# A change to a kernel

A Trainium2 kernel in raw Bass. Each change is traced through the code before it is run; then its result is given, and at the end why.

## The inputs

From the reference program:

~~~python
D_MODEL = 1024
BATCH = 1
SEQ = 512
DEPTH = 2
N_A_LAYERS = DEPTH // 2
N_B_LAYERS = DEPTH - N_A_LAYERS
D_SSM = D_MODEL
SSM_GROUP = 16
N_GROUPS = D_SSM // SSM_GROUP
STATE = 64
N_HEADS = 16
HEAD_DIM = 64
D_ATT = N_HEADS * HEAD_DIM
D_FF = 2816
CONV_W = 3
Q_BLOCK = 128
EPS = 1e-6
DT_MIN = 1e-3
DT_MAX = 1e-1
CTX_LEN = 256
GRID_W = 64
ROPE_BASE = 10000.0
GQA_HEADS = 8
GQA_KV_HEADS = 2
GQA_HEAD_DIM = 64
MLA_HEADS = 8
MLA_Q_RANK = 256
MLA_KV_RANK = 128
MLA_NOPE_DIM = 64
MLA_ROPE_DIM = 32
MLA_V_DIM = 64
ATTN_WIDTH = GQA_HEADS * GQA_HEAD_DIM + MLA_HEADS * MLA_V_DIM
ATTN_SPLITS = (GQA_HEADS * GQA_HEAD_DIM, GQA_KV_HEADS * GQA_HEAD_DIM, GQA_KV_HEADS * GQA_HEAD_DIM,
               MLA_Q_RANK, MLA_KV_RANK, MLA_ROPE_DIM, ATTN_WIDTH)
ATTN_IN = (GQA_HEADS + 2 * GQA_KV_HEADS) * GQA_HEAD_DIM + MLA_Q_RANK + MLA_KV_RANK + MLA_ROPE_DIM + ATTN_WIDTH
HY_WIDTH = D_MODEL
HY_ORDER = 2
HY_SHORT = 3
HY_BANDS = 16
HY_EMB = 1 + 2 * HY_BANDS
HY_FFN = 64
def setup_inputs(seed=0):
    out = dict(first_inputs(seed))
    for name, value in second_inputs(seed + 1).items():
        if name != "x":
            out[name + "_2"] = value
    return out
def setup_inputs(seed=0):
    import zlib
    import numpy as np
    out = dict(_drawn_inputs(seed))
    spreads = {}
    factors = {'norm_mix': 5.403,
     'norm_ffn': 2.794,
     'norm_kv': 5.363,
     'norm_final': 2.871,
     'ssm_a_re': 8.0,
     'ssm_b_re': 3.208,
     'ssm_b_im': 3.172,
     'ssm_c_re': 3.218,
     'ssm_c_im': 3.164,
     'ffn_conv_b': 8.0,
     'ctx_2': 3.129,
     'ada_b_2': 4.483,
     'norm_w_2': 4.952,
     'attn_q_norm_2': 8.0,
     'attn_k_norm_2': 8.0,
     'mla_q_norm_2': 8.0,
     'mla_kv_norm_2': 8.0,
     'hy_conv_b_2': 21.495,
     'hy_ffn_b1_2': 4.393,
     'hy_ffn_b2_2': 3.472,
     'hy_freq_2': 8.0}
    for name, (base, spread) in spreads.items():
        noise = np.random.default_rng([zlib.crc32(name.encode()), seed]).standard_normal(out[name].shape)
        drawn = base * np.exp(spread * noise) if base else spread * noise
        out[name] = __import__('jax').numpy.asarray(drawn.astype(out[name].dtype))
    for name, factor in factors.items():
        out[name] = (out[name] * factor).astype(out[name].dtype)
    return out
~~~

## The kernel

This version passes the check below. Parts that the changes do not touch are left out, as marked.

~~~python
from contextlib import ExitStack
import numpy as np
import concourse.bass as bass
from concourse import mybir
ALU = mybir.AluOpType
ACT = mybir.ActivationFunctionType
AX = mybir.AxisListType
F32 = mybir.dt.float32
F32R = mybir.dt.float32r
P = 128
D = 1024
KT = D // P
# ... lines 13 to 24 left out
PANEL = 8 * 256
SLOTS = 4
# ... lines 27 to 38 left out
for _name, _w in (("mix0", 8), ("mix1", 8), ("ffn0", 8), ("ffn1", 8), ("kv", 8), ("final", 8), ("nw0", 8),
# ... lines 40 to 44 left out
NCOLS = _n
MATS = {n: i for i, n in enumerate(("ident", "ones", "negtri", "negones", "blk", "rope", "later"))}
def build(nc, A, out):
    ctx = ExitStack()
    with ctx:
# ... lines 50 to 53 left out
        X = sb("X", KT * L)[:, :].rearrange("p (k t) -> p k t", k=KT)
        mats = sb("mats", len(MATS) * P)
        cols = sb("cols", NCOLS)
# ... lines 57 to 62 left out
        with nc.sbuf_tensor("Hb", [P, KT * L], F32) as Hb, nc.sbuf_tensor("ring", [P, SLOTS * PANEL], F32) as ring, \
                nc.sbuf_tensor("big", [P, BIG], F32) as big:
            pass
        with nc.sbuf_tensor("h_hi", [P, KT * L], F32R) as h_hi, nc.sbuf_tensor("raw", [P, 4 * HALF], F32) as raw, \
                nc.sbuf_tensor("h_lo", [P, KT * L], F32R) as h_lo, nc.sbuf_tensor("f_hi", [P, FT * L], F32R) as f_hi, \
                nc.sbuf_tensor("f_lo", [P, FT * L], F32R) as f_lo, nc.sbuf_tensor("w_hi", [P, 2 * HALF], F32R) as w_hi, \
                nc.sbuf_tensor("w_lo", [P, 2 * HALF], F32R) as w_lo, \
                nc.sbuf_tensor("ffn_buf", [P, BIG - 2 * FT * L - 4 * HALF], F32) as ffn_buf:
            pass
        with nc.sbuf_tensor("fore", [P, KT * L + SLOTS * PANEL + 26624], F32), \
                nc.sbuf_tensor("tail", [P, BIG - 26624], F32R) as tail:
            pass
        ctx.enter_context(nc.sbuf_tensor("rest", [P, KT * L + SLOTS * PANEL + BIG], F32))
        H = Hb[:, :].rearrange("p (k t) -> p k t", k=KT)
# ... lines 77 to 80 left out
        def col(n, i=0, r=P):
            return cols[0:r, COLS[n] + i:COLS[n] + i + 1]
        bank_full = [sem(f"bank_full{b}") for b in range(8)]
        bank_free = [sem(f"bank_free{b}") for b in range(8)]
        slot_full = [sem(f"slot_full{s}") for s in range(SLOTS)]
        raw_full = [sem(f"raw_full{s}") for s in range(4)]
        S = {n: sem(n) for n in (
            "consts_in", "x_in0", "x_in1", "x_in2", "x_in3", "ssm_in", "sq_ready", "sq_used", "h_ready", "x_ready",
            "dve_step", "act_step", "pool_step", "ssm_par_act", "ba_ready", "pw_ready", "hid_one", "d_in", "ada_in0",
            "ada_in1", "w_hi", "w_lo", "w_read", "h_raw", "yt_hi", "h_hi", "h_lo", "gate_hi", "ada_step",
            "ada_sums", "masks_ready", "ca_ready", "bbz_ready", "x_states", "k_diag", "t_zero", "t_in0", "t_in_pool0", "t_in1", "t_in_pool1", "t_in2", "t_in_pool2", "t_in3", "t_in_pool3",
            "conv_base", "silu_ready", "ln_ready", "sp_raw", "cum_done", "s_lat",
            "rn_ready", "ctx_ready", "lat_scaled", "x_normed", "sq_sum",
            "ks_hi", "ks_both", "qs_hi", "qs_both", "qs_last",
            "q_split", "k_split", "q_both0", "q_both1", "q_both2", "q_both3", "k_both",
            "w3_in", "conv_done", "lo_done", "k_rest", "q_low",
            "v_read",
# ... lines 98 to 104 stand in the diff
        freed, filled, last_release, tile = [0] * 8, [0] * 8, [None] * 8, {}
        turn = [0]
        def take(pe, key, bank=None, n=1, release=None):
            if bank is None:
                bank = turn[0] % 8
                turn[0] += 1
            for r in {last_release[b] for b in range(bank, bank + n)} - {None}:
                pe.wait_ge(*r)
            filled[bank] += 1
            if release is None:
                freed[bank] += 1
                release = (bank_free[bank], freed[bank])
            for b in range(bank, bank + n):
                last_release[b] = release
            assert key not in tile, key
            tile[key] = (bank, filled[bank], release)
            return psum[:, bank:bank + n, :] if n > 1 else psum[:, bank, :]
# ... lines 122 to 124 left out
        def full(key):
            return bank_full[tile[key][0]], tile[key][1]
        def free(key):
            return tile[key][2]
        def fills(ins, key):
            ins.then_inc(bank_full[tile[key][0]], 1)
# ... lines 131 to 133 left out
        loads, occupant, loaded, ring_turn = [], [[] for _ in range(SLOTS)], [0] * SLOTS, [0]
        def panel(pe, src, kts, width=256):
            s = ring_turn[0] % slots_used[0]
            ring_turn[0] += 1
            loads.append([src, ring[:, s * PANEL:s * PANEL + kts * width], slot_full[s], occupant[s]])
            loaded[s] += 16
            pe.wait_ge(slot_full[s], loaded[s])
            return s, ring[:, s * PANEL:s * PANEL + kts * width].rearrange("p (k n) -> p k n", k=kts)
        def panel_done(s, after):
            occupant[s] = [after]
# ... lines 144 to 155 left out
        def half_panel(pe, src, kts):
            n = len(half_read)
            half_width.append(kts * P)
            after = raw_after[n % 4] if n - half_first[0] < 4 else [(S["w_lo"], n - 3)]
            loads.append([src, raw[:, (n % 4) * HALF:(n % 4) * HALF + kts * P], raw_full[n % 4], after])
# ... lines 161 to 167 left out
        def leave_halves(h_read):
# ... lines 169 to 171 left out
            ring_turn[0] = 0
# ... lines 173 to 199 left out
        AP = ring[:, 3 * PANEL:3 * PANEL + 2048].rearrange("p (a j r g) -> p a j r g", a=2, j=SIZE, r=2)
# ... lines 201 to 203 left out
        BBZ = ring[:, 2 * PANEL:3 * PANEL].rearrange("p (r g h) -> p r g h", r=2, g=GH)
# ... lines 205 to 221 left out
        SM = small[:, :].rearrange("p (a g) -> p a g", g=32)
# ... lines 223 to 274 left out
        WT = [Hb[:, 0:ZW], Hb[:, ZW:2 * ZW], Hb[:, 2 * ZW:3 * ZW], ring[:, 2 * PANEL:2 * PANEL + ZW]]
# ... lines 276 to 334 left out
        def norm_src(name):
# ... lines 336 to 349 left out
            return [X[:, k, :] for k in range(KT)], L, "ones", D
        R_RELEASE = {"final": ("x_normed", 8), "nw0": ("lat_scaled", 8), "ctx": ("ctx_ready", 8),
                     "final2": ("out_done", 8)}
        WIDE_NORMS = ("mix0", "ffn0", "kv", "ffn1", "ctx", "nw0", "nw1", "final2")
        SUMMED = {"ffn0": 8, "kv": 16, "ffn1": 24, "nw0": 40, "nw1": 58, "final2": 66}
        def sq_of(name, k):
            if name in ("mix0", "ffn0", "ffn1"):
# ... lines 357 to 384 left out
        def _(pe):
            n_sq = [0]
            nh = [0]
            def keep_clock(n, bank=None):
                b = turn[0] % 8 if bank is None else bank
# ... lines 390 to 393 left out
            def sum_product(o, w, v, first, last):
                for j in range(4):
                    i = pe.matmul(o[32 * j:32 * j + 32, 0:P], w, v[:, j * P:(j + 1) * P], start=first, stop=last,
                                  skip_group_check=True)
                return i
            def sums_before(name):
                o = take(pe, ("norm", name))
# ... lines 401 to 405 left out
            def sums_last(name):
# ... lines 407 to 409 left out
                fills(sum_product(ps(("norm", name)), w, sq_of(name, KT - 1), False, True), ("norm", name))
            def factor(name):
                def mid(t):
# ... lines 413 to 415 left out
                    if t == 1:
                        if name == "kv":
                            o = take(pe, ("rc", name))
                            pe.wait_ge(S["rn_ready"], WIDE_NORMS.index(name) + 1)
                            fills(pe.transpose(o[:, 0:P], rows_of(name), mat("ident")), ("rc", name))
                        spread(name)
                return mid
            def norm(name):
                src, n, m, _ = norm_src(name)
                o = take(pe, ("norm", name))
                for k in range(len(src)):
                    pe.wait_ge(S["sq_ready"], n_sq[0] + 1)
                    n_sq[0] += 1
                    if name in WIDE_NORMS:
                        for j in range(n // P):
                            i = pe.matmul(o[32 * j:32 * j + 32, 0:P], mat("ones")[:, 0:32],
                                          sq_of(name, k)[:, j * P:(j + 1) * P], start=k == 0, stop=k == len(src) - 1, skip_group_check=True)
                    else:
                        i = pe.matmul(o[:, 0:n], mat(m), sq[:, (k % 4) * L:(k % 4) * L + n], start=k == 0,
                                      stop=k == len(src) - 1)
                    if k < len(src) - 1 and name != "ctx":
                        i.then_inc(S["sq_used"], 1)
                fills(i, ("norm", name))
                if name in WIDE_NORMS and name not in ("mix0", "ctx", "nw1"):
                    spread(name)
            def spread(name):
                key, r, n = ("rb", name), R_RELEASE.get(name), norm_src(name)[1]
                keep_clock(3 if name == "final2" else 0)
                o = take(pe, key, release=r and (S[r[0]], r[1]))
# ... lines 445 to 449 left out
                fills(i, key)
            def x_release(base, m):
                return None if base is None else (S["x_ready"], base + m + 1)
            def lin(name, w, nb, src, kts=KT, wait=None, n=L, ms=2, x_base=None, beside=None):
                for p_ in range(nb):
                    s, wp = panel(pe, w[p_][:, :], kts)
                    for m in range(ms):
                        key = (name, ms * p_ + m)
                        o = take(pe, key, release=x_release(x_base, ms * p_ + m))
                        for k in range(kts):
                            if wait and p_ == 0 and m == 0:
                                wait(k)
                            i = pe.matmul(o[:, 0:n], wp[:, k, m * P:(m + 1) * P], src(k), start=k == 0,
                                          stop=k == kts - 1)
                        fills(i, key)
                        if beside:
                            beside(ms * p_ + m)
# ... lines 467 to 488 stand in the diff
                        fills(pe.transpose(o[:, 0:P], rows_of("mix0"), mat("ident")), ("rb", "mix0"))
                panel_done(s, full(key))
            nh[0] += 8
            for t in range(8):
                key = ("U", t)
                if t == 0:
                    for nb in range(4):
                        for jt in range(2):
                            pe.wait_ge(*free(("u", nb, jt)))
                o = take(pe, key, bank=t % 4)
# ... lines 499 to 503 left out
                fills(i, key)
            for t in range(16):
# ... lines 506 to 508 left out
                o = take(pe, key)
# ... lines 510 to 512 left out
                fills(i, key)
            for t in range(8):
                key = ("V", t)
                o = take(pe, key)
# ... lines 517 to 528 left out
                fills(i, key)
            for t in range(8):
                key = ("K", t)
                o = take(pe, key)
# ... lines 533 to 539 left out
                fills(i, key)
            tiles = [take(pe, ("Y", t)) for t in range(8)]
            for q in range(2):
                for gh in range(2):
                    pe.wait_ge(S[f"t_in{2 * q + gh}"], 64)
                    pe.wait_ge(S[f"t_in_pool{2 * q + gh}"], 64)
                    for t in range(4 * q, 4 * q + 4):
                        for g_ in range(4):
                            pe.matmul(tiles[t][gh * 64:gh * 64 + 64, g_ * P:(g_ + 1) * P], U[:, gh * GH + 4 * t + g_, :],
                                      T[:, gh, q, :, 4 * (t % 4) + g_, :], start=g_ == 0, stop=False, skip_group_check=True)
            pe.wait_ge(S["x_states"], 1)
            for t in range(8):
                for g_ in range(4):
                    gi = 4 * t + g_
                    for gh in range(2):
                        h0 = gh * 64
                        for r, ca in enumerate((CAR, CAI)):
                            i = pe.matmul(tiles[t][h0:h0 + 64, g_ * P:(g_ + 1) * P], XST[h0:h0 + 64, 0:64, r, gi],
                                          ca[h0:h0 + 64, gi, 1:9, :].rearrange("p j h -> p (j h)"),
                                          start=False, stop=r == 1, skip_group_check=True)
                fills(i, ("Y", t))
            for m in range(8):
                key = ("YT", m)
                h0, ci = (m // 4) * 64, m % 4
                o = take(pe, key)
# ... lines 565 to 570 left out
                fills(i, key)
            def lin_split(key_of, w, tiles, hi_wait, lo_wait, beside=None, x_base=None, h=(HHI, HLO), mid=None, row_last=False):
                h_of, l_of = [(lambda k, v=v: v[k] if isinstance(v, list) else v[:, k, :]) for v in h]
                for t in range(tiles):
                    key = key_of(t)
                    o = take(pe, key, release=x_release(x_base, t))
# ... lines 577 to 588 left out
                    fills(i, key)
                    half_read.append(full(key))
# ... lines 591 to 599 left out
            lags_at.append(len(loads) + 4)
            lin_split(lambda t: ("glu", t), A["ssm_w_glu"], 16, lambda k: pe.wait_ge(S["yt_hi"], k + 1),
                      lambda k: pe.wait_ge(*free(("YT", k))))
            def ada_turn(j):
                key = ("ada", j)
                o = take(pe, key)
# ... lines 606 to 608 left out
                fills(i, key)
            def ffn(l):
# ... lines 611 to 613 left out
                lin_split(lambda t: (f"up{l}", t), A[f"ffn_w_up{l}"], 2 * FT, h_hi_wait(f"ffn{l}"), h_lo_wait(f"ffn{l}"), beside,
                          h=H_PARTS[f"ffn{l}"], mid=factor(f"ffn{l}"), row_last=True)
                for m in range(KT):
                    key = (f"down{l}", m)
                    o = take(pe, key, release=x_release(8 + 16 * l, m))
                    for kc in range(3):
                        kn = min(KT, FT - KT * kc)
                        hi, lo = half_panel(pe, A[f"ffn_w_down{l}"][m][:, kc * HALF:kc * HALF + kn * P], kn)
# ... lines 622 to 628 left out
                        if kc < 2:
                            i.then_inc(S["w_read"], 1)
                            half_read.append((S["w_read"], 16 * l + 2 * m + kc + 1))
                        else:
                            fills(i, key)
                            half_read.append(full(key))
                    for j in ADA_DOWN[m - 1] if l == 0 and m else ():
                        ada_turn(j)
                    if m == 3 and l:
                        norm("ctx")
# ... lines 639 to 641 left out
            lin_split(lambda t: ("k", t), A["kv_k"], 8, h_hi_wait("kv"), h_lo_wait("kv"), h=H_PARTS["kv"],
                      mid=factor("kv"), row_last=True, beside=lambda t: ada_turn(ADA_UP + 7) if t == 1 else None)
            for c in range(2):
                tiles = [take(pe, ("v", c, t)) for t in range(4)]
                for q in range(4):
                    hi, lo = half_panel(pe, A["kv_v"][4 * c + q][:, :], KT)
                    hi, lo = (w.rearrange("p k n -> p (k n)").rearrange("p (k n) -> p k n", k=2) for w in (hi, lo))
                    for t in range(4):
# ... lines 650 to 654 left out
                        if q == 3:
                            fills(i, ("v", c, t))
                    if q < 3:
                        i.then_inc(S["v_read"], 1)
                        half_read.append((S["v_read"], 3 * c + q + 1))
                    else:
                        half_read.append(full(("v", c, 3)))
            lin_split(lambda t: ("q", t), A["attn_w_q"], 8, h_hi_wait("mix1"), h_lo_wait("mix1"),
# ... lines 663 to 665 left out
            def scores(h):
# ... lines 667 to 677 left out
                for i in (1, 3, 2, 0):
                    if i == 1:
                        take(pe, ("zA", h), bank=3 * (h % 2) + 1, n=2)
                    if i == 0:
                        take(pe, ("zB", h), bank=3 * (h % 2))
                    pe.matmul(zblk(o, i), KS[:, h, i * P:(i + 1) * P], Q_TWICE[h][:, i * P:L], start=i != 3, stop=False,
                              skip_group_check=True)
                    pe.matmul(zblk(o, i), K_ALONE[h % 2][i], Q_LOW[h // 2][:, i * P:L], start=False, stop=False,
                              skip_group_check=True)
                    m = pe.matmul(zblk(o, i)[:, 0:P], masks[:, 0, :], masks[:, 1, :], start=False, stop=False,
                                  skip_group_check=True)
                    if i == 2:
                        fills(m, ("zA", h))
                fills(m, ("zB", h))
            def cumulate(h):
# ... lines 693 to 696 left out
                def tri(i, sp):
                    return pe.matmul(zblk(o, i), NEGTRI, sp[:, ZAT[i]:ZAT[i] + L - P * i], start=False, stop=True,
                                     skip_group_check=True)
                def later(i, sp):
                    for j in range(i + 1, 4):
                        m = pe.matmul(zblk(o, i, P * (j - i)), NEGONES, sp[:, ZAT[j]:ZAT[j] + L - P * j], start=False,
                                      stop=True, skip_group_check=True)
# ... lines 704 to 715 left out
                m = pe.matmul(zblk(o, 0), NEGTRI, SPL[:, 0:L], start=False, stop=True, skip_group_check=True)
                m.then_inc(S["cum_done"], 1)
            def values(t, late):
# ... lines 719 to 723 left out
                o = ps(key) if late else take(pe, key, bank=6 + t % 2)
# ... lines 725 to 728 left out
                for i in (1, 2, 3) if late else (0,):
                    for h in (2 * t, 2 * t + 1):
                        r = 64 * (h % 2)
                        m = pe.matmul(o[r:r + 64, i * P:L], VT[:, i, h * HD:(h + 1) * HD],
                                      WT[h % 4][:, ZAT[i]:ZAT[i] + L - P * i], start=i == 0, stop=i == 3,
                                      skip_group_check=True)
                if late:
                    fills(m, key)
# ... lines 737 to 745 left out
            lin_split(lambda t: ("wo", t), A["attn_w_o"], 8, o_wait, o_wait, x_base=16, h=(LATE_HI, LATE_LO))
# ... lines 747 to 749 left out
            ring_turn[0] = 2
            kv_s, kvp = panel(pe, A["in_kv"][0][:, :], KT)
            ckv_s, ckvp = panel(pe, A["in_ckv"][0][:, :], KT, width=192)
            lat = lambda k: HA[:, k, LC:LA]
            ctx_k = lambda k: XC[:, k, :]
            def keys(what, seg, src, n):
                wp, c0, c1, r0 = {"ka": (kvp, 0, P, 0), "ckv": (ckvp, 0, P, 0), "kpe": (ckvp, P, 192, 64)}[what]
                o = take(pe, (what, seg))
                for k in range(KT):
                    i = pe.matmul(o[r0:r0 + c1 - c0, 0:n], wp[:, k, c0:c1], src(k), start=k == 0, stop=k == KT - 1)
                fills(i, (what, seg))
            def token_values(seg, src, n):
                o = take(pe, ("va", seg))
# ... lines 763 to 766 left out
                fills(i, ("va", seg))
# ... lines 768 to 779 left out
            norm(SMALL_NORMS[0])
            token_values(1, lat, L)
            norm(SMALL_NORMS[1])
            panel_done(kv_s, full(("va", 1)))
            lat_hi, lat_lo = (lambda k: pe.wait_ge(S["lat_hi"], k + 1)), (lambda k: pe.wait_ge(S["lat_lo"], k + 1))
            lin_split(lambda t: ("cq", t), A["in_cq"], 2, lat_hi, lat_lo, beside=lambda m: norm(SMALL_NORMS[2]) if m else None,
# ... lines 786 to 788 left out
            norm(SMALL_NORMS[3])
            keys("kpe", 1, lat, L)
            panel_done(ckv_s, full(("kpe", 1)))
            lin_split(lambda t: ("qa", t), A["in_q"], 4, lat_hi, lat_lo,
                      beside=lambda m: norm(SMALL_NORMS[4 + m // 2]) if m % 2 == 0 else None, h=(LAT_HI, LAT_LO))
            lin_split(lambda t: ("gate", t), A["in_gate"], 8, lat_hi, lat_lo,
                      beside=lambda m: norm(SMALL_NORMS[6 + m]) if m < 3 else None, h=(LAT_HI, LAT_LO))
# ... lines 796 to 798 left out
            for t in (4, 0, 1, 2, 3):
                key = ("rot", t)
                o = take(pe, key, bank=t)
                fills(pe.matmul(o, mat("rope"), QA[:, t, :] if t < 4 else KA2[:, LC:LA], start=True, stop=True), key)
            s, wp = panel(pe, A["mla_w_uq"][0][:, :], 2, width=1024)
            def queries(key, c, bank):
                o = take(pe, key, bank=bank)
                for k in range(2):
                    i = pe.matmul(o, wp[:, k, c * P:(c + 1) * P], CQ[:, k, :], start=k == 0, stop=k == 1)
                fills(i, key)
            for t in range(4):
                queries(("qm", t), t, bank=(5, 6, 7, 0)[t])
            for g in range(2):
                queries(("qpe", g), 4 + g, bank=(5, 7)[g])
                queries(("qturn", g), 6 + g, bank=(6, 4)[g])
            panel_done(s, full(("qturn", 1)))
            s, wp = panel(pe, A["mla_w_ukv"][0][:, :], 1, width=1024)
            for t in range(4):
                for seg, (a, b) in enumerate(((0, LC), (LC, LA))):
                    key = ("km", t, seg)
                    o = take(pe, key, bank=seg + 2 * (t % 2))
                    fills(pe.matmul(o[:, 0:b - a], wp[:, 0, t * P:(t + 1) * P], CKV[:, a:b], start=True, stop=True), key)
            for t in range(6):
                key = ("vm", t)
                o = take(pe, key, bank=t % 4)
                fills(pe.matmul(o, CKV[:, t * P:(t + 1) * P], wp[:, 0, 512:1024], start=True, stop=True), key)
            panel_done(s, full(key))
            def sm_scores(n):
                h, qt = sm_head(n)
                key = ("s", n)
                o = take(pe, key, bank=2 * (n % 2), n=2)
# ... lines 830 to 835 left out
                if n == 32:
                    pe.wait_ge(S["q_pe_in"], 128)
# ... lines 838 to 841 left out
                    pe.wait_ge(S["km_ready"], 8)
# ... lines 843 to 850 left out
                fills(i, key)
            def sm_turn(n):
                for c in range(2):
                    key = ("pt", n, c)
                    o = take(pe, key, bank=4 + c)
# ... lines 856 to 860 left out
                    fills(i, key)
            def sm_values(p_):
                t, q = p_ // 4, p_ % 2
                key = ("o2", p_ // 2)
                if q == 0:
                    take(pe, key, bank=6 + (p_ // 2) % 2)
# ... lines 867 to 874 left out
                for m in range(6):
                    for a in range(2):
                        h = 2 * t + a
                        v = VA[:, m, a * 64:a * 64 + 64] if h < 8 else VM[:, m, (h - 8) * 64:(h - 7) * 64]
                        pe.matmul(o[64 * a:64 * a + 64, q * P:(q + 1) * P], v, PT[(2 * p_ + a) % 4][:, m, :],
                                  start=m == 0, stop=m == 5, skip_group_check=True)
                for a in range(2):
                    pe.wait_ge(S["diag"], 2 * p_ + a + 1)
                    i = pe.matmul(o[64 * a:64 * a + 64, (2 + q) * P:(3 + q) * P], mat("ones")[:, 0:64],
                                  DIAG[:, (2 * p_ + a) % 8, :], start=True, stop=True, skip_group_check=True)
                if q:
                    fills(i, key)
# ... lines 887 to 895 left out
            def hidden(m):
# ... lines 897 to 899 left out
                o = take(pe, ("hid", i_))
                pe.wait_ge(*((S["hid_ready"], 1) if i_ else (S["hid_in"], 32)))
                w, h = (small[0:64, 64:128], HID[0][0:64, :]) if i_ else (small[0:33, 0:64], EMB[0:33, :])
                fills(pe.matmul(o[0:64, :], w, h, start=True, stop=True), ("hid", i_))
            enter_halves([full(("s", 39))])
            lin_split(lambda t: ("wo2", t), A["attn_w_out"], 8, lambda k: pe.wait_ge(S["g_hi"], k + 1),
                      lambda k: pe.wait_ge(S["g_lo"], k + 1), beside=hidden, x_base=32, h=H_PARTS["wo2"])
            leave_halves(full(("wo2", 7)))
            pe.wait_ge(S["hid_ready"], 2)
# ... lines 909 to 911 left out
            def filter_norm(u):
                key = ("nrm", u)
                o = take(pe, key)
                pe.wait_ge(S["abs_sum"], u + 1)
                for c in range(4):
                    i = pe.matmul(o[:, c:c + 1], FSUM[u % 2][:, c * P:(c + 1) * P], mat("ones")[:, 0:1], start=True, stop=True)
                fills(i, key)
            def filters(u):
                for d, t in FILTERS:
                    key = ("f", u, d, t)
                    o = take(pe, key)
# ... lines 923 to 926 left out
                    fills(i, key)
# ... lines 928 to 933 left out
            for u in range(4):
                if u < 3:
                    filters(u + 1)
                for f in range(2):
                    for a, (tab, par) in enumerate(((FWDC, 0), (FWDC, 1), (FWDS, 0), (FWDS, 1))):
                        key = ("fs", u, f, a)
                        o = take(pe, key)
# ... lines 941 to 945 left out
                        fills(i, key)
                if u < 3:
                    filter_norm(u)
            def z_turn(o_, hf):
                for t in range(4):
                    key = ("zt", o_, hf, t)
                    o = take(pe, key)
# ... lines 953 to 958 left out
                    fills(i, key)
            def z_spectrum(o_, hf, f):
                u = 4 * o_ + 2 * hf + f
                for a, (tab, par) in enumerate(((FWDC, 0), (FWDC, 1), (FWDS, 0), (FWDS, 1))):
                    key = ("sp", u, a)
                    o = take(pe, key)
# ... lines 965 to 969 left out
                    fills(i, key)
            def z_back(o_, hf):
                keys = [("y", o_, 4 * hf + c) for c in range(4)]
                for f in range(2):
                    for c in range(4):
                        if f == 0:
                            take(pe, keys[c])
# ... lines 977 to 979 left out
                        for par in range(2):
                            for q, tab in enumerate((INVC, INVS)):
                                i = pe.matmul(o[:, par * 256:par * 256 + 256], YW[:, f, 2 * q + par, c * P:(c + 1) * P],
                                              tab[:, f, par * 256:par * 256 + 256], start=f == 0 and q == 0 and par == 0,
                                              stop=f == 1 and q == 1, skip_group_check=True)
                        if f:
                            fills(i, keys[c])
            def convolve(t):
                if t == 1:
                    filter_norm(3)
                if t in SPEC_LOAD_AT:
                    u = SPEC_LOAD_AT[t]
                    loads.append([spec[u // 4, (u // 2) % 2, u % 2], SPEC, S["spec_in"],
# ... lines 993 to 1001 left out
            spectra_at.append(len(loads) + 4)
            lin_split(lambda t: (f"z{t // 8}" if t < 24 else "zg", t % 8), A["hy_in"], 32, h_hi_wait("nw1"), h_lo_wait("nw1"),
                      beside=convolve)
            lin_split(lambda t: ("wo3", t), A["hy_w_out"], 8, lambda k: pe.wait_ge(S["z_hi"], k + 1),
                      lambda k: pe.wait_ge(S["z_lo"], k + 1), x_base=40, h=H_PARTS["wo3"], row_last=True)
            sums_before("final2")
            keep_clock(2)
            sums_last("final2")
            spread("final2")
        @block.sync
        def _(sp):
# ... lines 1013 to 1025 stand in the diff
                if n == lags_at[0]:
                    sp.wait_ge(S["t_zero"], 1)
                    for q in range(2):
                        sp.wait_ge(S["k_diag"], 2 + q)
                        for hf in range(2):
                            for j in range(0, CH, 2):
                                put(T[16 * j:16 * j + 16, hf, q, j:CH, :, :], KA[16 * hf:16 * hf + 16, q, 0:CH - j, :, :],
                                    f"t_in{2 * q + hf}")
                if n == spectra_at[0]:
                    for u in range(8):
                        sp.wait_ge(S["spec_used"], u + 1)
                        put(spec[u // 4, (u // 2) % 2, u % 2], SPO[:, :], "spec_out")
# ... lines 1038 to 1040 left out
            for i in range(4):
                sp.wait_ge(S["out_done"], 2 * i + 2)
                put(out[:, 2 * i:2 * i + 2, :], X[:, 2 * i:2 * i + 2, :], "result_out")
            sp.wait_ge(S["result_out"], 64)
        @block.scalar
        def _(act):
# ... lines 1047 to 1053 left out
            def norm(name, ready=None, then=None, mid=None):
                src, n, _, d = norm_src(name)
                if name in WIDE_NORMS:
                    act.preload_act_table_set("sqrt_and_others")
                if name in WIDE_NORMS[2:]:
                    act.wait_ge(*full(("rb", WIDE_NORMS[WIDE_NORMS.index(name) - 2])))
                for k, s in enumerate(src):
                    if ready:
                        ready(k)
                    if k >= 4:
                        act.wait_ge(S["sq_used"], n_used[0] + k - 3)
                    act.activation(sq[:, (k % 4) * L:(k % 4) * L + n], s, ACT.Square).then_inc(S["sq_ready"], 1)
                n_used[0] += len(src) - 1
                if then is not None:
                    split_hi(then)
                if mid is not None:
                    split_hi(mid)
                act.wait_ge(*full(("norm", name)))
                if name in WIDE_NORMS:
                    dst = rows_of(name)
                    o = ps(("norm", name))[0:n // 4, 0:P]
                else:
                    dst, o = rms[:, 0:n], ps(("norm", name))[:, 0:n]
                frees(act.activation(dst, o, ACT.Sqrt, bias=eps[0:o.shape[0], :], scale=1.0 / d), ("norm", name))
                if then is not None:
                    split_hi(then + 1)
# ... lines 1080 to 1097 left out
            def gained(name, k):
                act.activation(H_PARTS[name][0][:, k, :], X[:, k, :], ACT.Copy, scale=col(name, k)).then_inc(S["h_hi"], 1)
            def row(name, k):
# ... lines 1101 to 1105 left out
                act.activation(sq_of(name, k), X[:, k, :], ACT.Square).then_inc(S["sq_ready"], 1)
            def root(name):
                if name not in ("nw0", "nw1", "final2"):
                    act.preload_act_table_set("sqrt_and_others")
                act.wait_ge(*full(("norm", name)))
                frees(act.activation(rows_of(name), ps(("norm", name))[:, 0:P], ACT.Sqrt,
                                     bias=col("eps") if name == "nw0" else eps, scale=1.0 / D), ("norm", name))
# ... lines 1113 to 1117 left out
            def context_root():
                act.wait_ge(*full(("norm", "ctx")))
                frees(act.activation(rows_of("ctx"), ps(("norm", "ctx"))[0:LC // 4, 0:P], ACT.Sqrt,
                                     bias=eps[0:LC // 4, :], scale=1.0 / D), ("norm", "ctx"))
            act.wait_ge(S["ssm_in"], 16)
            act.activation(SM[:, 3, :], SM[:, 2, :], ACT.Exp).then_inc(S["ssm_par_act"], 1)
            def square_mix0(k):
                act.wait_ge(S[f"x_in{k // 2}"], 16)
                act.activation(sq_of("mix0", k).rearrange("p (t m) -> p m t", t=4),
                               X[:, k, :].rearrange("p (m t) -> p m t", t=4), ACT.Square).then_inc(S["sq_ready"], 1)
# ... lines 1128 to 1137 left out
            act.wait_ge(*full(("norm", "mix0")))
            frees(act.activation(rows_of("mix0"), ps(("norm", "mix0"))[:, 0:P], ACT.Sqrt, bias=eps, scale=1.0 / D),
                  ("norm", "mix0"))
            act.wait_ge(S["cols_in"], 16)
            act.activation(small[:, 616:632], cols[:, COLS["c"]:COLS["c"] + 16], ACT.Silu).then_inc(S["s_lat"], 1)
            for nb in range(4):
                for jt in range(2):
                    key = ("u", nb, jt)
                    act.wait_ge(*full(key))
                    if nb == 0 and jt == 0:
                        act.wait_ge(*free(("rb", "mix0")))
                    for jj in range(2):
                        v = ps(key)[:, jj * 256:jj * 256 + 256].rearrange("p (g h) -> p g h", g=16)
                        i = act.activation(UTM[:, 16 * nb:16 * nb + 16, 2 * jt + jj, :], v, ACT.Copy,
                                           scale=R4[:, 2 * jt + jj:2 * jt + jj + 1])
                        if jj:
# ... lines 1154 to 1330 left out
            def small_root(i):
# ... lines 1332 to 1335 left out
                act.wait_ge(*full(("norm", name)))
                frees(act.activation(rms[:, 0:n], ps(("norm", name))[:, 0:n], ACT.Sqrt, bias=eps, scale=1.0 / d),
                      ("norm", name))
# ... lines 1339 to 1381 left out
            def sm_exp(n):
                act.wait_ge(S["neg_max"], n + 1)
# ... lines 1384 to 1394 left out
            def gated_hi(t):
                act.wait_ge(*free(("o2", 2 * t + 1)))
                if t == 0:
                    act.wait_ge(S["km_ready"], 8)
                    act.wait_ge(S["q_split"], 16)
                    act.wait_ge(S["q_pe_in"], 128)
# ... lines 1401 to 1411 left out
            def hidden(i):
                act.wait_ge(S["arg_ready"], 2 + i)
                act.activation(HID[i][0:64, :], ARG[0:64, :], ACT.Sin).then_inc(S["hid_ready"], 1)
# ... lines 1415 to 1421 left out
            act.wait_ge(S["hid_ready"], 2)
# ... lines 1423 to 1431 left out
            for u in range(4):
# ... lines 1433 to 1435 left out
                for t in range(4):
                    n = 4 * u + t
                    for d in range(2):
                        act.wait_ge(*free(("f", u, d, t)))
                        if n >= 2:
                            act.wait_ge(*((S["larger"], n - 1) if d else (S["abs_used"], n - 1)))
                        act.activation((FAB, ODD_ABS)[d][t % 2], FE[u % 2][:, d, t, :], ACT.Abs).then_inc(S["absr"], 1)
# ... lines 1443 to 1500 left out
        def _(pool):
# ... lines 1502 to 1522 left out
            for hf in range(2):
                pool.dma_start(scr[16 * hf:16 * hf + 16, 0:GH], A["ssm_d"][:, hf * GH:(hf + 1) * GH]).then_inc(S["d_in"], 16)
# ... lines 1525 to 1551 left out
            def ada_load(j):
# ... lines 1553 to 1556 left out
                pool.dma_start(ada_weights(j), A[f"ada_w{j // 24}"][j % 24][:, :].rearrange("p (k n) -> p k n", k=KT)) \
# ... lines 1558 to 1604 left out
            for n in range(HALVES):
# ... lines 1606 to 1608 left out
                if n == 2 * FT + 5:
                    pool.wait_ge(*full(("up1", 2 * FT - 1)))
                    pool.dma_start(XC[:, :, :], A["ctx"][:, :, :]).then_inc(S["ctx_in"], 16)
            pool.wait_ge(S["x_ready"], 32)
            pool.wait_ge(*full(("norm", "nw0")))
            pool.dma_start(ROPE[:, :, :], A["rope"][:, :, :]).then_inc(S["rope_in"], 16)
# ... lines 1615 to 1629 left out
            for h in range(8):
                pool.tensor_copy(KM[64:96, h, :], KPE[64:96, :]).then_inc(S["km_ready"], 1)
            for g in range(2):
                pool.wait_ge(S["roped"], g + 1)
                for j in range(4):
                    pool.dma_start(QM[64:96, 4 * g + j, :], QPE[g][32 * j:32 * j + 32, :]).then_inc(S["q_pe_in"], 16)
            pool.dma_start(small[0:64, 0:128], A["hy_w12"][:, :]).then_inc(S["hid_in"], 16)
            pool.dma_start(EMB[0:33, :], A["emb"][:, :]).then_inc(S["hid_in"], 16)
# ... lines 1638 to 1642 left out
            pool.dma_start(W3[0:65, :], A["hy_w3"][:, :]).then_inc(S["w3_in"], 16)
            pool.dma_start(DEC[:, :, :], A["decay"][:, :, :]).then_inc(S["dec_in"], 16)
# ... lines 1645 to 1648 left out
            pool.dma_start(DFT[:, :], A["dft"][:, :]).then_inc(S["dft_in"], 16)
            for u in range(4):
# ... lines 1651 to 1655 left out
                for t in range(4):
# ... lines 1657 to 1659 left out
                    else:
                        pool.wait_ge(S["abs_used"], 4 * u + t)
                        i = pool.tensor_tensor(FSUM[u % 2], FSUM[u % 2], FAB[t % 2], ALU.add)
                    i.then_inc(S["abs_used"], 1)
                pool.wait_ge(S["abs_used"], 4 * u + 4)
                pool.sem_inc(S["abs_sum"], 1)
# ... lines 1666 to 1668 left out
        def _(dve):
# ... lines 1670 to 1676 left out
            def inv_rms(name):
                _, n, _, _ = norm_src(name)
                dve.wait_ge(*free(("norm", name)))
# ... lines 1680 to 1688 left out
            def norm(name, gain, dst, shift=None, sig="h_ready"):
                src, n, _, _ = norm_src(name)
                r = inv_rms(name)
                for k, s in enumerate(src):
                    if shift is None:
                        STT(dst(k), s, gain(k), r, ALU.mult, ALU.mult).then_inc(S[sig], 1)
                    else:
                        step(STT(dst(k), s, gain(k), r, ALU.mult, ALU.mult))
                        if k:
                            dve.wait_ge(S["dve_step"], steps[0] - 1)
                            TS(dst(k - 1), dst(k - 1), shift(k - 1), None, ALU.add).then_inc(S[sig], 1)
                if shift is not None:
                    own()
                    TS(dst(k), dst(k), shift(k), None, ALU.add).then_inc(S[sig], 1)
# ... lines 1703 to 1710 left out
            for q in range(2):
# ... lines 1712 to 1718 left out
                step(STT(rq, kq, -PI_HI, th, ALU.mult, ALU.add))
                own()
                step(STT(rq, kq, -PI_MID, rq, ALU.mult, ALU.add))
                own()
                step(STT(rq, kq, -PI_LO, rq, ALU.mult, ALU.add))
                own()
                if q:
                    step(TS(rq, rq, float(np.pi / 2), None, ALU.add))
                    own()
                i = TS(rq, rq, PI_SAFE, -PI_SAFE, ALU.min, ALU.max)
# ... lines 1729 to 1735 stand in the diff
                   col("mix0", k), None, ALU.mult).then_inc(S["h_ready"], 1)
            dve.wait_ge(S["ssm_par_act"], 3)
            step(dve.memset(PW[:, 0, 0, :], 1.0))
            step(dve.memset(PW[:, 1, 0, :], 0.0))
            step(TT(PW[:, 0, 1, :], mag, cs, ALU.mult))
            step(TT(PW[:, 1, 1, :], mag, sn, ALU.mult))
            own()
            def bc(v, a):
                return v.rearrange("p (a g) -> p a g", a=1).broadcast_to([P, a, 32])
            t1, t2 = PTMP[:, 0, :, :], PTMP[:, 1, :, :]
# ... lines 1746 to 1757 left out
            fr, fi, den, am1, ta, tb = (SM[:, 13 + q, :] for q in range(6))
# ... lines 1759 to 1768 left out
            step(TT(tb, am1, aim, ALU.mult))
            own()
            step(TT(fr, fr, ta, ALU.add))
            step(TT(fi, fi, tb, ALU.subtract))
# ... lines 1773 to 1787 left out
            dve.wait_ge(*free(("norm", "mix0")))
            dve.reciprocal(rows_of("mix0"), rows_of("mix0")).then_inc(S["rn_ready"], 1)
# ... lines 1790 to 1793 left out
            own()
            step(dve.tensor_copy(BB_PS[:, :, :, :], BB[:, :, :, :]))
            own()
            dve.wait_ge(*full(("rb", "mix0")))
            frees(dve.tensor_copy(R4, ps(("rb", "mix0"))[:, 0:P:32]), ("rb", "mix0"))
            step(TS(BB[:, 1, :, :], BB[:, 1, :, :], -1.0, None, ALU.mult))
            BAv = BA[:, :, :, :].rearrange("p r g (j h) -> p r g j h", j=CH)
            for j in range(CH):
                cmul((BAv[:, 0, :, j, :], BAv[:, 1, :, j, :]), BB_PS[:, 0, :, :], BB_PS[:, 1, :, :], PW[:, 0, 7 - j, :],
                     PW[:, 1, 7 - j, :], BTMP[:, 0, :, :], BTMP[:, 1, :, :])
# ... lines 1804 to 1809 stand in the diff
            dve.memset(ring[:, 2 * PANEL:3 * PANEL], 0.0).then_inc(S["bbz_ready"], 1)
            dve.wait_ge(S["bbz_ready"], 1)
            for hf in range(2):
                rr = slice(64 * hf, 64 * hf + 64)
                dve.tensor_copy(BBZ[rr, :, :, 16 * hf:16 * hf + 16].rearrange("p r g h -> p (r g) h"),
                                BB[rr, :, :, :].rearrange("p r g h -> p (r g) h")).then_inc(S["bbz_ready"], 1)
            for r_ in range(2):
                step(dve.tensor_copy(AP[:, r_, 0, 0, :], PW[:, r_, 8, :]))
            own()
            for w in (1, 2, 4, 8):
# ... lines 1820 to 1900 left out
            def rest(name, k):
                hi, lo = H_PARTS[name]
                dve.wait_ge(S["h_hi"], SPLIT_AT[name] + k + 1)
                STT(lo[:, k, :], X[:, k, :], col(name, k), hi[:, k, :].bitcast(F32), ALU.mult, ALU.subtract) \
                    .then_inc(S["h_lo"], 1)
            for m in range(8):
# ... lines 1907 to 1912 left out
                TT(X[:, m, :], X[:, m, :], t, ALU.add).then_inc(S["x_ready"], 1)
# ... lines 1914 to 1918 left out
            def add_x(name, gatecol=None, beside=None, factor=None, then=None, squares=None):
                for m in range(8):
# ... lines 1921 to 1926 left out
                    if factor:
# ... lines 1928 to 1931 left out
                        i = TT(X[:, m, :], DOWN_R, X[:, m, :], ALU.add)
                    elif gatecol is None:
                        i = TT(X[:, m, :], ps(key), X[:, m, :], ALU.add)
                    else:
                        i = STT(X[:, m, :], ps(key), gatecol(m), X[:, m, :], ALU.mult, ALU.add)
# ... lines 1937 to 1965 left out
            def ada_reduce(j):
# ... lines 1967 to 1969 left out
                frees(dve.tensor_reduce(av, ps(key)[:, 0:nv * P].rearrange("p (v n) -> p v n", v=nv), AX.X, ALU.add), key)
            def ada_finish():
                for j in range(48):
                    dve.wait_ge(*free(("ada", j)))
                for l in range(2):
                    n = 2 - l
                    av = ada[:, 48 * l:48 * l + 48].rearrange("p (m c) -> p m c", c=2)
                    bv = cols[:, COLS[f"adab{l}"]:COLS[f"adab{l}"] + 24].rearrange("p (m a) -> p m a", a=1) \
                        .broadcast_to([P, 24, n])
                    nv = cols[:, COLS[f"nw{l}"]:COLS[f"nw{l}"] + 8].rearrange("p (m a) -> p m a", a=1) \
# ... lines 1980 to 1986 left out
                fv = cols[:, COLS["final"]:COLS["final"] + 8]
# ... lines 1988 to 1998 left out
            def norm_split(name, gain, shift, ks, r):
# ... lines 2000 to 2003 left out
                for k in ks:
# ... lines 2005 to 2007 left out
                    step(STT(v, X[:, k, :], gain(k), r, ALU.mult, ALU.mult))
# ... lines 2009 to 2019 left out
            def ffn(l):
# ... lines 2021 to 2058 left out
                def finish(m):
# ... lines 2060 to 2063 left out
                    if m == 5:
                        dve.wait_ge(*free(("norm", "ctx")))
# ... lines 2066 to 2146 left out
            dve.wait_ge(*free(("norm", "nw0")))
            dve.reciprocal(rows_of("nw0"), rows_of("nw0")).then_inc(S["rn_ready"], 1)
            dve.wait_ge(*full(("rb", "nw0")))
            for k in range(KT):
                STT(HA[:, k, LC:LA], X[:, k, :], adac(0, 1, k), ps(("rb", "nw0")), ALU.mult, ALU.mult) \
# ... lines 2152 to 2167 left out
            dve.wait_ge(S["rope_in"], 16)
# ... lines 2169 to 2186 left out
            def rope_queries(g):
# ... lines 2188 to 2194 left out
                TT(QPE[g], QPE[g], turned, ALU.add).then_inc(S["roped"], 1)
# ... lines 2196 to 2202 left out
            def sm_max(n):
# ... lines 2204 to 2209 left out
                TS(small[:, 576 + n % 4:577 + n % 4], mx, -sm_scale(n), None, ALU.mult).then_inc(S["neg_max"], 1)
# ... lines 2211 to 2269 left out
            def hidden(m):
# ... lines 2271 to 2279 left out
                if m == 7:
                    dve.memset(EMB[0:65, 0:2 * P], 0.0).then_inc(S["first_ready"], 1)
                    dve.wait_ge(S["first_ready"], 1)
                    dve.wait_ge(S["hid_ready"], 2)
# ... lines 2284 to 2289 left out
            dve.wait_ge(S["dec_in"], 16)
# ... lines 2291 to 2301 left out
            def decay(u):
                def largest(t):
                    n = 4 * u + t
                    dve.wait_ge(S["absr"], 2 * n + 2)
                    TT(FAB[t % 2], FAB[t % 2], ODD_ABS[t % 2], ALU.max).then_inc(S["larger"], 1)
                if u >= 2:
                    dve.wait_ge(*full(("fs", u - 2, 1, 3)))
                    dve.wait_ge(S["absr"], 8 * (u - 1))
                for d, t in FILTERS:
# ... lines 2311 to 2313 left out
                    if (u, d, t) == (0, 1, 0):
                        dve.wait_ge(*free(("norm", "nw1")))
# ... lines 2316 to 2575 left out
~~~

## The check

Each version is built for the chip and then run in the instruction-level simulator with its race detector on. The run must end, and the outputs must be finite and agree with the reference within bounds. A version can fail by a data race, a semaphore race, a deadlock, NaN or inf, wrong values, a read of memory that it has not written, or a refusal by the build. The simulator fills memory that was never written with NaN and refuses most reads of bytes that still belong to an earlier tile.

## Change 1, to the kernel above

~~~diff
--- before.py
+++ after.py
@@ -98,7 +98,7 @@
             "neg_ready", "lat_hi", "lat_lo", "g_hi", "g_lo", "z_hi", "z_lo", "sp_hi", "sp_lo", "k_zeroed", "k_alone0", "k_alone1",
             "cols_in", "bc_in",
             "diag", "o2_part",
-            "rope_in", "roped", "q_pe_in", "km_ready", "neg_max", "hid_in", "hid_ready", "dec_in", "absr", "abs_used", "abs_sum",
+            "rope_in", "roped", "mix0_in", "first_half", "q_pe_in", "km_ready", "neg_max", "hid_in", "hid_ready", "dec_in", "absr", "abs_used", "abs_sum",
             "evod", "spec_out", "spec_in", "spec_read", "spec_used", "yw", "cs_ready",
             "zs_ready", "z_ready", "gate2", "out_done", "ctx_in", "dft_in", "result_out", "kpe_ready", "qkv_ready",
             "arg_ready", "w3_mixed", "first_ready", "larger")}
@@ -467,22 +467,40 @@
                     panel_done(s, full(key))
             def h_wait(k):
                 pe.wait_ge(S["h_ready"], nh[0] + k + 1)
-            for nb in range(4):
+            halves_in = [ring[:, 4 * 256 * i:4 * 256 * (i + 1)] for i in range(2)]
+            half_full = (S["first_half"], slot_full[0])
+            for i in range(2):
+                loads.append([A["ssm_w_in"][0][:, 4 * 256 * i:4 * 256 * (i + 1)], halves_in[i], half_full[i], []])
+            loaded[0] += 16
+            ring_turn[0] += 1
+            first = [take(pe, ("u", 0, jt), bank=2 + jt) for jt in range(2)]
+            for i in range(2):
+                pe.wait_ge(half_full[i], 16)
+                wp = halves_in[i].rearrange("p (k n) -> p k n", k=4)
+                for q in range(2):
+                    for tb in range(4):
+                        for k in (4 * i + 2 * q, 4 * i + 2 * q + 1):
+                            if tb == 0:
+                                h_wait(k)
+                            m = pe.matmul(first[tb // 2][:, (tb % 2) * 256:(tb % 2) * 256 + 256], H[:, k, tb * P:(tb + 1) * P],
+                                          wp[:, k % 4, :], start=k == 0 and tb % 2 == 0, stop=k == KT - 1,
+                                          skip_group_check=True)
+                        if k == KT - 1 and tb % 2:
+                            fills(m, ("u", 0, tb // 2))
+            panel_done(0, full(("u", 0, 1)))
+            pe.wait_ge(S["consts_in"], 16)
+            norm("mix0")
+            for nb in range(1, 4):
                 s, wp = panel(pe, A["ssm_w_in"][nb][:, :], KT)
                 for jt in range(2):
                     key = ("u", nb, jt)
                     o = take(pe, key, bank=(2 + 2 * nb + jt) % 4)
                     for jj in range(2):
                         for k in range(KT):
-                            if nb == 0 and jt == 0 and jj == 0:
-                                h_wait(k)
                             t0 = (2 * jt + jj) * P
                             i = pe.matmul(o[:, jj * 256:jj * 256 + 256], H[:, k, t0:t0 + P], wp[:, k, :],
                                           start=k == 0, stop=k == KT - 1)
                     fills(i, key)
-                    if nb == 0 and jt == 0:
-                        pe.wait_ge(S["consts_in"], 16)
-                        norm("mix0")
                     if (nb, jt) == (1, 0):
                         o = take(pe, ("rb", "mix0"), bank=1)
                         pe.wait_ge(S["rn_ready"], 1)
@@ -1013,13 +1031,15 @@
             def put(dst, src, s):
                 sp.dma_start(dst, src).then_inc(S[s], 16)
             put(SM[:, 0:3, :], A["ssm_a"][:, :, :], "ssm_in")
-            put(cols[:, :], A["cols"][:, :], "cols_in")
-            for i in range(2):
-                put(X[:, 2 * i:2 * i + 2, :], A["x"][:, 2 * i:2 * i + 2, :], f"x_in{i}")
+            put(cols[:, 0:KT], A["cols"][:, 0:KT], "mix0_in")
+            put(X[:, 0:2, :], A["x"][:, 0:2, :], "x_in0")
             for n, (src, dst, landed, after) in enumerate(loads):
                 if n == 1:
+                    put(X[:, 2:4, :], A["x"][:, 2:4, :], "x_in1")
+                if n == 2:
                     for i in range(2, 4):
                         put(X[:, 2 * i:2 * i + 2, :], A["x"][:, 2 * i:2 * i + 2, :], f"x_in{i}")
+                    put(cols[:, KT:NCOLS], A["cols"][:, KT:NCOLS], "cols_in")
                     put(BRAW[:, :, :, :], A["ssm_b"][:, :, :, :], "bc_in")
                     put(CC[:, :, :, :], A["ssm_c"][:, :, :, :], "bc_in")
                     put(mats[:, :], A["mats"][:, :], "consts_in")
@@ -1729,7 +1749,7 @@
                 step(i)
             own()
             dve.sem_inc(S["arg_ready"], 1)
-            dve.wait_ge(S["cols_in"], 16)
+            dve.wait_ge(S["mix0_in"], 16)
             for k in range(KT):
                 dve.wait_ge(S[f"x_in{k // 2}"], 16)
                 TS(H[:, k, :].rearrange("p (t m) -> p t m", t=4), X[:, k, :].rearrange("p (m t) -> p t m", t=4),
@@ -1804,6 +1824,7 @@
                 own()
             dve.sem_inc(S["ba_ready"], 1)
             dve.wait_ge(S["consts_in"], 16)
+            dve.wait_ge(S["cols_in"], 16)
             dve.tensor_copy(masks[:, 0, :], mat("ident")).then_inc(S["masks_ready"], 1)
             dve.tensor_copy(masks[:, 1, :], mat("later")).then_inc(S["masks_ready"], 1)
             dve.wait_ge(*full(("u", 3, 1)))
~~~

### Trace

1. The hunks, in diff order.
 - Semaphore names: `mix0_in` and `first_half` are added.
 - PE: panel 0 of `ssm_w_in` becomes two loads into ring slot 0, signalled on `first_half` and `slot_full[0]`. Tiles `("u",0,0)` and `("u",0,1)` (banks 2 and 3) are filled in an interleaved order. `norm("mix0")` moves after both, and the old loop runs nb 1 to 3.
 - SP: the `cols` load is split at column 8 (`mix0_in`, `cols_in`). `x_in1` moves to n == 1. `x_in2`, `x_in3`, the remaining columns, `bc_in` and `consts_in` move to n == 2.
 - DVE: the wait before writing H becomes `mix0_in`.
 - DVE: a `cols_in` wait is added before the mask copies.

2. Names and counts. `mix0_in` gets one put of 16 and one wait at 16. `first_half` gets one load of 16 and one wait at 16. `slot_full[0]` gets 16 from load 1, and `loaded[0] += 16` records it, so the next `panel` in slot 0 waits for 32. Load 0 does not touch `slot_full[0]`. Its second load carries `after = occupant[0]`, and SP has by then waited on `full(("u",0,1))` for the first glu half; PE can fill that tile only after passing the wait at 16. So no later increment can satisfy the wait at 16 early. This use of the counter is ordered.

3. Do the halves hold the right weights? PANEL is 2048 elements. Half i covers 1024*i to 1024*(i+1), on both source and destination. The old view was `(k n)` with n = 256, so half 0 holds k = 0..3 and half 1 holds k = 4..7. The code reads `wp[:, k % 4, :]`: k = 4 reads entry 0 of half 1, and k = 7 reads entry 3. The two destinations are disjoint and end at 2048, inside slot 0. `ring_turn` goes to 1, as one `panel` call would have left it.

4. Loop trips.
 - i=0, q=0, tb=0: k = 0, 1 into bank 2 columns 0:256, after `h_wait(0)` and `h_wait(1)`.
 - tb=1: k = 0, 1 into bank 2 columns 256:512. tb=2 and tb=3 do the same in bank 3.
 - A middle trip, i=0, q=1: k = 2, 3. A later one, i=1, q=0: k = 4, 5.
 - The last, i=1, q=1: k = 6, 7 with stop at k=7. After the k loop k is 7, so `fills` runs at tb=1 for `("u",0,0)` and at tb=3 for `("u",0,1)`, once each.
 The lhs `H[:, k, tb*P:(tb+1)*P]` equals the old `t0 = (2*jt+jj)*P`, and the output half `(tb % 2)*256` equals the old jj*256. Every product from k=0 to 7 lands once in each quarter.

5. Does an open group lose its partial sum? `start=k == 0 and tb % 2 == 0` fires at tb=0 (bank 2) and tb=2 (bank 3) only. The Trainium skill, on PSUM, says the first flag clears written bits over the whole bank in the touched quadrants, and a matmul without it overwrites where the bit is clear and adds where it is set. At tb=1, k=0 the bits for columns 256:512 were just cleared by tb=0, and tb=0 set bits only in columns 0:256. It therefore overwrites; k=1 adds. No later start reaches either bank before both groups end. `skip_group_check=True` covers the flag pattern. This is the delicate line, and its order is right.

6. Banks after the move. `norm("mix0")` takes no explicit bank, and the `take` calls with explicit banks do not advance `turn`, so it gets the same turn bank as before. The nb=1 tiles use (4+jt)%4 = 0 and 1, nb=2 uses 2 and 3, and nb=3 uses 0 and 1. Each `take` waits on `last_release`. `("rb","mix0")` in bank 1 still sits between `("u",1,0)` and `("u",1,1)`. ACT reads bank 2 only after `full(("u",0,0))`, which increments on the tb=1, k=7 matmul; the remaining tb=2 and tb=3 matmuls write bank 3. No shared bank is accessed without order.

7. Can the changed order deadlock? SP's loads 0 and 1 have `after = []`. SP issues `x_in0`, load 0, `x_in1` and load 1, then at n == 2 all remaining puts before that load's own waits. DVE needs `mix0_in` and `x_in0..3`, all reachable. PE needs both halves and `h_ready` 1..8, then `consts_in`, issued at n == 2 with no dependence on PE. ACT supplies the squares from `x_in`, not from u tiles, so `norm("mix0")` receives `sq_ready`. ACT then waits on the norm tile, then `cols_in`, then `("u",0,0)`, which is already filled. DVE's reciprocal waits for the norm release, and PE waits for `rn_ready` only after `("u",1,0)`. No cycle appears. The third load follows the n == 2 puts, and any slot-0 reuse waits for `("u",0,1)`, which depends on loads 0 and 1 alone.

8. Is `cols` read before it lands? The first DVE reader is `col("mix0", k)`, in columns 0 to 7: `mix0` heads the name tuple with width 8, and KT = 8. The code that sets the starting count is left out; nothing printed precedes this name. `mix0_in` covers those bytes. The other DMA writes 8:NCOLS, a disjoint range. ACT waits on `cols_in` before reading column `c`; its earlier mix0 Sqrt uses `eps`, distinct from `col("eps")`, and already ran ahead of ACT's own `cols_in` wait. DVE between H and the new wait uses SM, PW and BB in the printed lines, no `col`. Later DVE column reads follow the added wait. Pool's column reads, if any, are in lines left out.

9. X and other operands. DVE and ACT wait on `x_in{k // 2}` per pair, so moving `x_in1` to n == 1 breaks nothing. `bc_in` and `consts_in` keep their counts of 32 and 16. PE waits on `consts_in` before `norm("mix0")`, which reads `ones`; the new u matmuls read only H and the ring.

10. Load numbering. One more entry lies in `loads`, yet `lags_at` and `spectra_at` are taken as `len(loads) + 4`, so both shift along. `panel_done(0, full(("u",0,1)))` protects both halves: the skill's TensorE page has matmuls complete in program order, and the last reader of the slot is the tb=3, k=7 matmul.

11. Weighing. The riskiest new access is the interleaved accumulation in banks 2 and 3, closed by the start only on even tb at k=0. Second is the split `cols` load, closed by `mix0_in` and the added `cols_in` wait; the remaining doubt is a column reader in an unprinted line. The forecast is that the version passes.

Verdict before the run: it passes the check (chance of passing: 88 in 100).

### Result

The version passed the check. It also gave the right result on a Trainium2 chip.

## Why change 1 passed

A near version failed with a semaphore race:

~~~text
SemaphoreRace: PE (I-53) waits for semaphore $116 slot_full0 >= 16, which can be met by SP (I-10907) (incremented it to 16) and also by SP (I-10909) (incremented it to 32): on hardware the wait may pass after either.
~~~

From that version to this one:

~~~diff
--- before.py
+++ after.py
@@ -99,5 +99,5 @@
             "cols_in", "bc_in",
             "diag", "o2_part",
-            "rope_in", "roped", "mix0_in", "q_pe_in", "km_ready", "neg_max", "hid_in", "hid_ready", "dec_in", "absr", "abs_used", "abs_sum",
+            "rope_in", "roped", "mix0_in", "first_half", "q_pe_in", "km_ready", "neg_max", "hid_in", "hid_ready", "dec_in", "absr", "abs_used", "abs_sum",
             "evod", "spec_out", "spec_in", "spec_read", "spec_used", "yw", "cs_ready",
             "zs_ready", "z_ready", "gate2", "out_done", "ctx_in", "dft_in", "result_out", "kpe_ready", "qkv_ready",
@@ -469,11 +469,12 @@
                 pe.wait_ge(S["h_ready"], nh[0] + k + 1)
             halves_in = [ring[:, 4 * 256 * i:4 * 256 * (i + 1)] for i in range(2)]
+            half_full = (S["first_half"], slot_full[0])
             for i in range(2):
-                loads.append([A["ssm_w_in"][0][:, 4 * 256 * i:4 * 256 * (i + 1)], halves_in[i], slot_full[0], []])
-            loaded[0] += 32
+                loads.append([A["ssm_w_in"][0][:, 4 * 256 * i:4 * 256 * (i + 1)], halves_in[i], half_full[i], []])
+            loaded[0] += 16
             ring_turn[0] += 1
             first = [take(pe, ("u", 0, jt), bank=2 + jt) for jt in range(2)]
             for i in range(2):
-                pe.wait_ge(slot_full[0], 16 * (i + 1))
+                pe.wait_ge(half_full[i], 16)
                 wp = halves_in[i].rearrange("p (k n) -> p k n", k=4)
                 for q in range(2):
~~~

The easiest place to break was the pair of loads that fill ring slot 0. SP issues them with only the `x_in1` put between them and with `after` set to `[]`, so no wait orders the increments of one against those of the other. In the near version both incremented `slot_full[0]`, and PE waited with `pe.wait_ge(slot_full[0], 16 * (i + 1))`. The message says exactly this: the wait for `slot_full0 >= 16` can be met by SP (I-10907) or SP (I-10909), likely the two half loads. Increments from the second load could let PE read the first half before it has landed.

Here `half_full = (S["first_half"], slot_full[0])` gives each load its own semaphore, and `pe.wait_ge(half_full[i], 16)` needs the whole count of that one load. `loaded[0] += 16` keeps the slot's total in step, so the next `panel` in slot 0 waits for 32. SP issues that later load only after a wait for `full(("u", 0, 1))`, which PE reaches only after its own wait at 16.

The rule comes from the message. The Trainium skill's DMA page supports it for the chip: two DMAs in flight must not share a semaphore when a wait counts only one of them, since an intermediate value does not tell which bytes have landed. The accumulation is kept right by `start=k == 0 and tb % 2 == 0`, one bit clear per bank.

The trace in hindsight. The forecast was right. Step 2 decided it: one increment of 16 per semaphore before its wait, and the reuse of slot 0 ordered behind `full(("u", 0, 1))`. Step 5 closed the PSUM risk.

Step 2 is ambiguous in "Its second load carries": that load is a later panel's load, the second to increment `slot_full[0]`; the diff's own second load carries `[]`. Step 7 says too much in "which depends on loads 0 and 1 alone": `("u",0,1)` also needs `h_ready`, and so `mix0_in` and `x_in0` to `x_in3`; SP issues all of these before the third load, so the conclusion stands.

Steps 6, 7 and 8 rested partly on left-out lines: other users of the banks, the waits after the n == 2 puts, and the starting column count with unprinted readers of `cols`. The pass settles these doubts for the simulator, and the chip run gave the right result.

To carry over. When one load is split into two that are in flight together, check that each has its own semaphore, unless every wait on a shared one counts both, and that a wait on a load's own semaphore needs that load's full increment. Also check that the running total for later users of the slot matches what was moved to another semaphore.
